# A change to a kernel

A Trainium2 kernel in raw Bass. Each change is traced through the code before it is run; then its result is given, and at the end why.

## The inputs

From the reference program:

~~~python
D_MODEL = 1024
BATCH = 1
SEQ = 256
DEPTH = 2
GRID_W = 64
CTX_LEN = 256
HEAD_DIM = 64
Q_BLOCK = 128
ROPE_THETA = 10000.0
EPS = 1e-6
MIX_HALF = D_MODEL // 2
NA_HEADS = MIX_HALF // HEAD_DIM
NA_WIN_R = 8
NA_WIN_C = 16
DA_VDIM = 2 * HEAD_DIM
DA_HEADS = MIX_HALF // DA_VDIM
GQA_Q_HEADS = MIX_HALF // HEAD_DIM
GQA_KV_HEADS = GQA_Q_HEADS // 4
HY_WIDTH = MIX_HALF
HY_EMB_DIM = 33
HY_FILTER_ORDER = 64
HY_FAST_DECAY = 0.3
HY_SLOW_DECAY = 1.5
HY_DECAY_TARGET = 1e-2
FFN_HIDDEN = ((8 * D_MODEL // 3 + 255) // 256) * 256
NA_WIDTH = NA_HEADS * HEAD_DIM
DA_QK_WIDTH = DA_HEADS * 2 * HEAD_DIM
DA_V_WIDTH = DA_HEADS * DA_VDIM
EVEN_IN = 3 * NA_WIDTH + 2 * DA_QK_WIDTH + DA_V_WIDTH
EVEN_MIX = NA_WIDTH + DA_V_WIDTH
GQA_Q_WIDTH = GQA_Q_HEADS * HEAD_DIM
GQA_KV_WIDTH = GQA_KV_HEADS * HEAD_DIM
ODD_IN = GQA_Q_WIDTH + 2 * GQA_KV_WIDTH + 3 * HY_WIDTH
ODD_MIX = GQA_Q_WIDTH + HY_WIDTH
N_EVEN = (DEPTH + 1) // 2
N_ODD = DEPTH // 2
F32 = jnp.float32
NSA_HEADS = 8
def setup_inputs(seed=0):
    out = dict(first_inputs(seed))
    for name, value in second_inputs(seed + 1).items():
        if name != "x":
            out[name + "_2"] = value
    return out
def setup_inputs(seed=0):
    import zlib
    import numpy as np
    out = dict(_drawn_inputs(seed))
    spreads = {}
    factors = {'na_q_gain': 6.885,
     'na_k_gain': 7.295,
     'na_rpb': 8.0,
     'da_q_gain': 4.63,
     'da_k_gain': 4.161,
     'da_lambda_k1': 4.857,
     'da_lambda_q2': 5.088,
     'da_lambda_k2': 8.0,
     'gqa_q_gain': 8.0,
     'gqa_k_gain': 8.0,
     'hy_freq': 6.996,
     'rel_bias_2': 4.897,
     'ev_mix_norm_2': 7.458,
     'nsa_q_norm_2': 8.0,
     'nsa_k_norm_2': 8.0,
     'nsa_cmp_pos_2': 8.0,
     'mla_cq_norm_2': 8.0,
     'mla_ckv_norm_2': 8.0,
     'mla_q_norm_2': 8.0,
     'mla_k_norm_2': 8.0,
     'ev_ffn_norm_2': 3.776,
     'od_ffn_norm_2': 23.208,
     'moe_b_router_2': 58.768,
     'od_mix_norm_2': 4.102}
    for name, (base, spread) in spreads.items():
        noise = np.random.default_rng([zlib.crc32(name.encode()), seed]).standard_normal(out[name].shape)
        drawn = base * np.exp(spread * noise) if base else spread * noise
        out[name] = jnp.asarray(drawn.astype(out[name].dtype))
    for name, factor in factors.items():
        out[name] = (out[name] * factor).astype(out[name].dtype)
    return out
~~~

## The kernel

This version passes the check below. Parts that the changes do not touch are left out, as marked.

~~~python
from contextlib import ExitStack
import math
import numpy as np
import concourse.bass as bass
from concourse import mybir
F32 = mybir.dt.float32
F32R = mybir.dt.float32r
ALU = mybir.AluOpType
ACT = mybir.ActivationFunctionType
AX = mybir.AxisListType
P = 128
D = 1024
KT = D // P
TOK = 256
TT = 2 * TOK
GRID_W = 64
HEAD = 64
EPS = 1e-6
FF = 2816
FT = FF // P
FE = 1408
ET = FE // P
NE = 8
N_CMP, CMP_STRIDE, CMP_BLOCK = 15, 16, 32
BUCKETS = 32
MLA_QK, MLA_NOPE, MLA_ROPE = 96, 64, 32
# ... lines 27 to 32 left out
RING = 3
ADA_RING = 5
SLOT = 22 * P
UNITS = 3
SWIGLUS = 3
# ... lines 38 to 49 left out
    ("mla_q", 1), ("mla_k", 1), ("eff_norm", 8), ("od_norm", 8), ("of_norm", 8), ("convw", 24),
    ("router", 64), ("brouter", 8),
]
# ... lines 53 to 59 stand in the diff
    at, out = 0, {}
    for name, n in table:
# ... lines 62 to 65 left out
CCOL, NCON = columns(CONSTS)
class Signal:
    def __init__(self, sem):
        self.sem, self.base = sem, 0
    def at(self, k):
        return self.sem, self.base + k
    def advance(self, n):
        self.base += n
class Chain:
    def __init__(self, sem):
        self.sem, self.base = sem, 0
    def step(self, eng, ins):
        ins.then_inc(self.sem, 1)
        self.base += 1
        eng.wait_ge(self.sem, self.base)
class Machine:
    def __init__(self, nc, stack, dram):
        self.nc, self.dram = nc, dram
        def sb(name, shape):
            return stack.enter_context(nc.sbuf_tensor(name, shape, F32))
        def signal(name):
            return Signal(stack.enter_context(nc.semaphore(name)))
        self.x = sb("x_resid", [P, KT, TT])
        self.h = sb("h_act", [P, KT, TT])
        self.ring = sb("ring", [P, RING, SLOT])
        self.bias = sb("bias", [P, 16 * TOK])
        self.par = sb("par", [P, NPAR])
# ... lines 93 to 98 stand in the diff
        self.sums_ready = signal("sums_ready")
        self.root_ready = signal("root_ready")
# ... lines 101 to 112 left out
        self.up_ready = signal("up_ready")
        self.conv_mid = signal("conv_mid")
# ... lines 115 to 120 stand in the diff
        self.down_added = signal("down_added")
        self.norm_square = signal("norm_square")
# ... lines 123 to 135 left out
        self.swiglu_ready = signal("swiglu_ready")
# ... lines 137 to 148 left out
        self.acts_high = signal("acts_high")
        self.acts_low = signal("acts_low")
        self.weights_high = signal("weights_high")
        self.weights_low = signal("weights_low")
        self.unit_done = signal("unit_done")
# ... lines 154 to 156 left out
        self.landed = [signal(f"chunk_landed{i}") for i in range(RING)]
        self.ada_landed = [signal(f"ada_landed{i}") for i in range(ADA_RING)]
        self.vstep = Chain(stack.enter_context(nc.semaphore("vector_step")))
        self.astep = Chain(stack.enter_context(nc.semaphore("scalar_step")))
# ... lines 161 to 164 left out
        self.chunk = 0
        self.scratch = ExitStack()
    def open_scratch(self):
        def sb(name, width):
            return self.scratch.enter_context(self.nc.sbuf_tensor(f"{name}{self.chunk}", [P, width], F32))
# ... lines 170 to 177 left out
    def c(self, name, i=0, n=None, rows=P):
        a, b = CCOL[name]
        return self.con[0:rows, a + i:(a + i + n) if n else b]
    def slot(self, k):
        return self.ring[:, (self.chunk + k) % RING, :]
    def wait_chunk(self, pe, k, turns=0):
        g = self.chunk + k
        pe.wait_ge(self.landed[g % RING].sem, 16 * (g // RING + 1 + turns))
# ... lines 186 to 188 left out
    def refill(self, sp, frees):
        for k, (signal, value) in enumerate(frees):
            if self.chunk + k + RING < len(self.order):
                sp.wait_ge(*signal.at(value))
                self.load_chunk(sp, self.chunk + k + RING)
def product_stage(m, items, frees):
    nc = m.nc
    with nc.Block(no_gpsimd_drain=True) as block:
# ... lines 197 to 230 left out
    with nc.Block(no_gpsimd_drain=True) as block:
# ... lines 232 to 267 left out
def project_stage(m, tiles, frees, ones, inv_width, clear=()):
# ... lines 269 to 273 left out
    side = m.scr[:, 6 * TT:8 * TT].rearrange("p (b t) -> p b t", b=2)
# ... lines 275 to 278 left out
    turned = [i for i in range(n) if tiles[i]["turn"]]
    nth = {i: k for k, i in enumerate(turned)}
    with nc.Block(no_gpsimd_drain=True) as block:
# ... lines 282 to 298 left out
                    tiles[i]["multiply"](pe, m.bank[i % 3]).then_inc(m.product_ready.sem, 1)
# ... lines 300 to 306 left out
                if i >= 3 and tiles[i - 3]["turn"]:
# ... lines 308 to 351 left out
                if 0 <= j < n and tiles[j]["turn"]:
# ... lines 353 to 379 left out
def attention_stage(m, units):
# ... lines 381 to 386 left out
    NB, NT, NS = 6, 3, 3
# ... lines 388 to 390 left out
    top, total, inverse = m.small[:, 0:2 * NB], m.small[:, 2 * NB:3 * NB], m.small[:, 3 * NB:4 * NB]
# ... lines 392 to 394 left out
    with nc.Block(no_gpsimd_drain=True) as block:
# ... lines 396 to 430 left out
        def _(act):
            for i in range(n_steps + 2):
                if i < n_steps:
                    for s in of_step[i]:
# ... lines 435 to 439 left out
                        src = probs[:, s % NB, 0:mp["n"]] if biased else score_bank(s)[:, 0:mp["n"]]
# ... lines 441 to 443 left out
                if i >= 2:
# ... lines 445 to 450 left out
                    act.activation(turned[0:size, j % NT, 0:len(keys) * P], turn_bank(j)[0:size, 0:len(keys) * P],
                                   ACT.Copy).then_inc(m.turned_copied.sem, 1)
        @block.vector
        def _(dve):
            def maximum(s):
# ... lines 456 to 460 left out
                if mp["bias"] is None:
                    dve.reduce_max(t, score_bank(s)[:, 0:mp["n"]], AX.X, negate=True).then_inc(m.max_ready.sem, 1)
# ... lines 463 to 465 left out
                ins = dve.tensor_tensor_reduce(probs[:, s % NB, 0:w], score_bank(s)[:, 0:w], mp["bias"], -1.0, BIG,
                                               ALU.add, ALU.min, first)
# ... lines 468 to 478 left out
                    ins = dve.tensor_scalar(diag[:, s % NB, :], m.c("ident"), inv, None, ALU.mult)
                else:
                    ins = dve.tensor_scalar(diag[:, s % NB, :], m.c("ident"), inv, mp["weight"], ALU.mult, ALU.mult)
                ins.then_inc(m.diag_ready.sem, 1)
            def copy_out(u):
# ... lines 484 to 486 left out
                dve.tensor_copy(units[u]["out"], out_bank(u)[lo_p:hi_p, 0:P]).then_inc(m.values_copied.sem, 1)
            ended = {max(j for j, (v, _) in enumerate(steps) if v == u): u for u in range(len(units))}
# ... lines 489 to 497 stand in the diff
                if i - 4 in ended:
                    copy_out(ended[i - 4])
# ... lines 500 to 515 left out
class Split:
    def __init__(self, m, stack, tag, hidden):
        def sb(name, shape, kind=F32R):
            return stack.enter_context(m.nc.sbuf_tensor(f"{name}_{tag}", shape, kind))
        self.m = m
        self.w_high, self.w_low = sb("w_high", [P, UNITS, FE]), sb("w_low", [P, UNITS, FE])
        self.h_high, self.h_low = sb("h_high", [P, KT, TOK]), sb("h_low", [P, KT, TOK])
        self.y_high, self.y_low = sb("y_high", [P, hidden, TOK]), sb("y_low", [P, hidden, TOK])
        self.silu = sb("silu", [P, SWIGLUS, TOK], F32)
        self.prod = sb("prod", [P, SWIGLUS, TOK], F32)
    def raw(self, u):
        width = self.width
        return self.m.slot(u // 2)[:, u % 2 * width:(u % 2 + 1) * width]
    def high(self, act, u):
        return act.activation(self.w_high[:, u % UNITS, 0:self.width], self.raw(u), ACT.Copy)
    def low(self, dve, u):
        return dve.tensor_tensor(self.w_low[:, u % UNITS, 0:self.width], self.raw(u),
                                 self.w_high[:, u % UNITS, 0:self.width].bitcast(F32), ALU.subtract)
    def multiply(self, pe, out, u, w0, high, low, start, stop):
        b = u % UNITS
        w = slice(w0 * P, (w0 + 1) * P)
        pe.matmul(out, self.w_high[:, b, w], high, start=start, stop=False)
        pe.matmul(out, self.w_high[:, b, w], low, start=False, stop=False)
        return pe.matmul(out, self.w_low[:, b, w], high, start=False, stop=stop)
def unit_width(u, ups):
    return D if u < ups else FE
def ffn_stage(m, name, seq, layer, gate):
    nc = m.nc
    t0, t1 = seq * TOK, (seq + 1) * TOK
    ups, units = 2 * FT, 2 * FT + 2 * KT
    tap = (lambda j, i: m.par[:, bass.ds(j * 3 + (PCOL["fcw"][0] + layer * 3 * FT + i), 1)])
    shift = (lambda j: m.par[:, bass.ds(j + (PCOL["fcb"][0] + layer * FT), 1)])
    hold = ExitStack()
# ... lines 549 to 552 left out
    with nc.Block(no_gpsimd_drain=True) as block:
# ... lines 554 to 587 left out
            def high(u, turns):
                if u % 2 == 0:
                    m.wait_chunk(act, u // 2, turns)
                if u >= UNITS:
                    act.wait_ge(*m.unit_done.at(2 * RING * turns + (u - UNITS + 1)))
                s.width = unit_width(u, ups)
                s.high(act, u).then_inc(m.weights_high.sem, 1)
# ... lines 595 to 631 left out
        def _(dve):
            def low(u, turns):
                dve.wait_ge(*m.weights_high.at(2 * RING * turns + (u + 1)))
                s.width = unit_width(u, ups)
                s.low(dve, u).then_inc(m.weights_low.sem, 1)
# ... lines 637 to 646 left out
            def hidden(j, turns):
                at, b = j + RING * turns, j % SWIGLUS
                y_high = s.y_high[:, bass.ds(at, 1), :].rearrange("p a t -> p (a t)")
                y_low = s.y_low[:, bass.ds(at, 1), :].rearrange("p a t -> p (a t)")
# ... lines 651 to 659 left out
            def body(j, turns):
# ... lines 661 to 666 left out
                if j == 0:
                    for k in range(KT):
                        dve.wait_ge(*m.acts_high.at(k + 1))
                        dve.tensor_tensor(s.h_low[:, k, :], m.h[:, k, t0:t1], s.h_high[:, k, :].bitcast(F32),
                                          ALU.subtract).then_inc(m.acts_low.sem, 1)
            def add(k):
                dve.wait_ge(*m.unit_done.at(ups + 2 * k + 2))
                add_residual(dve, m, m.bank[6 + k % 2], k, t0, gate and gate(k, seq)).then_inc(m.down_added.sem, 1)
# ... lines 675 to 688 left out
    for signal in (m.unit_done, m.weights_high, m.weights_low):
        signal.advance(units)
    for signal in (m.silu_ready, m.swiglu_ready, m.hidden_high, m.hidden_ready):
        signal.advance(FT)
    if layer is not None:
        for signal in (m.conv_mid, m.conv_half, m.conv_ready):
# ... lines 695 to 699 left out
def add_residual(dve, m, bank, k, t0, gate):
    x = m.x[:, k, t0:t0 + TOK]
    if gate is None:
        return dve.tensor_tensor(x, bank[:, 0:TOK], x, ALU.add)
    return dve.scalar_tensor_tensor(out=x, in0=bank[:, 0:TOK], scalar=gate, in1=x, op0=ALU.mult, op1=ALU.add)
def add_residuals(dve, m, bank, k, tokens, gate):
    for f in range(tokens // TOK):
        last = add_residual(dve, m, bank[:, f * TOK:(f + 1) * TOK], k, f * TOK, gate and gate(k, f))
    return last
def out_stage(m, y, tokens, gate):
    def item(k):
        def multiply(pe, bank):
            w = m.slot(k // 2)[:, k % 2 * D:(k % 2 + 1) * D]
            for j in range(KT):
                last = pe.matmul(bank[:, 0:tokens], w[:, j * P:(j + 1) * P], y[:, j, 0:tokens],
                                 start=(j == 0), stop=(j == KT - 1))
            return last
# ... lines 717 to 835 stand in the diff
    select = sc[0:8, 512:512 + NE * P].rearrange("p (e c) -> p e c", e=NE)
    router = m.p("router").rearrange("p (k e) -> p k e", k=KT)
    with nc.Block(no_gpsimd_drain=True) as block:
        @block.tensor
        def _(pe):
            for t in range(2):
                for k in range(KT):
# ... lines 843 to 848 stand in the diff
                                 start=True, stop=True)
            last.then_inc(m.route_pe.sem, 1)
# ... lines 851 to 860 left out
        def _(dve):
# ... lines 862 to 865 left out
            prio = m.c("prio").unsqueeze(1).to_broadcast([P, 2, 8])
            wide = lambda ap: ap.unsqueeze(2).to_broadcast([P, 2, 8])
            for i, src in enumerate((logit, rest)):
# ... lines 869 to 873 left out
                if i == 0:
                    m.vstep.step(dve, dve.scalar_tensor_tensor(out=rest, in0=hit[0], scalar=NEG, in1=logit,
                                                               op0=ALU.mult, op1=ALU.add))
# ... lines 877 to 882 stand in the diff
            m.vstep.step(dve, dve.tensor_tensor(w1, ratio, w0, ALU.mult))
# ... lines 884 to 889 stand in the diff
            for b in range(4):
                m.vstep.step(dve, dve.tensor_copy(m.bias[:, b * 512:(b + 1) * 512], m.bank[2 + b][:, :]))
            m.vstep.step(dve, dve.memset(m.bias[:, NE * TOK:NE * TOK + 512], 0.0))
# ... lines 893 to 895 left out
def setup_stage(m):
# ... lines 897 to 900 left out
    with nc.Block(no_gpsimd_drain=True) as block:
        @block.sync
        def _(sp):
            sp.dma_start(m.par[:, :], m.dram["par"]).then_inc(m.setup_dma.sem, 16)
            sp.dma_start(m.con[:, :], m.dram["con"]).then_inc(m.setup_dma.sem, 16)
            sp.dma_start(early, m.dram["early"]).then_inc(m.setup_dma.sem, 16)
            sp.dma_start(m.x[:, :, :].rearrange("p k t -> p (k t)"), m.dram["x"]).then_inc(m.setup_dma.sem, 16)
# ... lines 908 to 914 left out
        def _(act):
            act.wait_ge(*m.rpb_cleared.at(1))
            act.dma_start(pad[:, 48:79], m.dram["rpb"]).then_inc(m.rpb_loaded.sem, 16)
# ... lines 918 to 932 left out
            act.activation(silu_c, m.p("c").rearrange("p (k s) -> p k s", k=KT), ACT.Silu).then_inc(m.silu_c.sem, 1)
# ... lines 934 to 940 left out
        def _(pe):
# ... lines 942 to 945 left out
            pe.matmul(m.bank[6][:, 0:2], m.c("ones", rows=64), lam, start=True, stop=True).then_inc(m.setup_pe.sem, 1)
# ... lines 947 to 976 left out
    with nc.Block(no_gpsimd_drain=True) as block:
# ... lines 978 to 1021 left out
    def multiply(pe, bank):
        w = m.slot(k // 2)[:, k % 2 * D:(k % 2 + 1) * D]
        for j in range(KT):
            last = pe.matmul(bank[:, 0:tokens], w[:, j * P:(j + 1) * P], m.h[:, j, 0:tokens],
                             start=(j == 0), stop=(j == KT - 1))
        return last
# ... lines 1028 to 1031 left out
    def multiply(pe, bank):
        for k in range(KT):
            last = pe.matmul(bank[:, 0:width], m.h[:, k, t * P:(t + 1) * P], weights(k),
                             start=(k == 0), stop=(k == KT - 1))
        return last
# ... lines 1037 to 1051 left out
    turn = (m.c("rot64"), m.c("cos"), m.c("sin"), TOK)
# ... lines 1053 to 1068 left out
    units = []
# ... lines 1070 to 1091 left out
    with nc.Block(no_gpsimd_drain=True) as block:
# ... lines 1093 to 1114 left out
    for signal in (m.squares_ready, m.sums_ready, m.root_ready, m.tile_normed):
# ... lines 1116 to 1127 left out
    turn = (m.c("rot64"), m.c("cos"), m.c("sin"), TOK)
# ... lines 1129 to 1136 left out
        def conv(dve, bank, i=i):
# ... lines 1138 to 1147 left out
    units = []
# ... lines 1149 to 1160 left out
    sc = m.scr
# ... lines 1162 to 1170 left out
    with nc.Block(no_gpsimd_drain=True) as block:
# ... lines 1172 to 1221 left out
                step(dve.scalar_tensor_tensor(out=bwd[:, t, :], in0=m.bank[2 + 2 * t][:, :], scalar=m.c("row0", t, 1),
                                              in1=decay[:, t, :], op0=ALU.mult, op1=ALU.mult))
# ... lines 1224 to 1238 left out
    tmp = m.scr[:, 2048:3072].rearrange("p (i c) -> p i c", i=2)
    dft = m.slot(1)
    with nc.Block(no_gpsimd_drain=True) as block:
# ... lines 1242 to 1330 left out
        def spread(dve, bank, i=i):
# ... lines 1332 to 1344 left out
        def multiply(pe, bank):
            for j in range(16):
                w = m.slot(2 * s + j // 8)[:, j % 8 * TOK + i * P:j % 8 * TOK + (i + 1) * P]
                last = pe.matmul(bank[:, 0:2 * N_CMP], w, blocks[:, s, j, :, :].rearrange("p g c -> p (g c)"),
                                 start=(j == 0), stop=(j == 15))
            return last
# ... lines 1351 to 1359 left out
        def multiply(pe, bank):
            w = m.p("cw2v").rearrange("p (i c) -> p i c", i=2)
            for i in range(2):
                last = pe.matmul(bank[0:N_CMP, 0:64], hid[:, 1, i, g * N_CMP:(g + 1) * N_CMP], w[:, i, :],
                                 start=(i == 0), stop=(i == 1))
            return last
# ... lines 1366 to 1368 left out
            dve.tensor_scalar(gate_c[:, g, :], gate[:, g, :, 0], m.c("valid", g, 1), None, ALU.mult)
# ... lines 1370 to 1379 left out
        def multiply(pe, bank):
            for s in range(2):
                h = 2 * pair + s
                for i in range(2):
                    last = pe.matmul(bank[0:MLA_QK, s * TOK:(s + 1) * TOK], uq[:, i, h * MLA_QK:(h + 1) * MLA_QK],
                                     cq[:, i, :], start=(i == 0), stop=(i == 1))
            return last
        return multiply
    def key(pair):
        def multiply(pe, bank):
            for s in range(2):
                h = 2 * pair + s
                pe.matmul(bank[0:64, s * TOK:(s + 1) * TOK], uk[:, h * 64:(h + 1) * 64], ckv, start=True, stop=True)
                last = pe.matmul(bank[64:96, s * TOK:(s + 1) * TOK], m.c("ident", 0, 32, rows=32), kr,
                                 start=True, stop=True)
            return last
# ... lines 1396 to 1401 left out
        def multiply(pe, bank):
            return pe.matmul(bank[:, :], ckv[:, t * P:(t + 1) * P], uv, start=True, stop=True)
# ... lines 1404 to 1406 left out
    units = []
# ... lines 1408 to 1440 left out
    parts = [cq[:, 0, :], cq[:, 1, :], ckv]
    with nc.Block(no_gpsimd_drain=True) as block:
# ... lines 1443 to 1475 left out
        def multiply(pe, bank):
            for s, i in enumerate(tiles):
                w = m.slot(i // 2)[:, i % 2 * D:(i % 2 + 1) * D]
                for j in range(KT):
                    last = pe.matmul(bank[:, s * TOK:(s + 1) * TOK], w[:, j * P:(j + 1) * P], m.h[:, j, 0:TOK],
                                     start=(j == 0), stop=(j == KT - 1))
            return last
# ... lines 1483 to 1485 left out
        def convolve(dve, bank, k=k):
# ... lines 1487 to 1498 left out
        def gate(dve, bank, k=k):
# ... lines 1500 to 1509 left out
    with m.nc.Block(no_gpsimd_drain=True) as block:
# ... lines 1511 to 1516 left out
    with m.nc.Block(no_gpsimd_drain=True) as block:
# ... lines 1518 to 1529 left out
        def column(layer, part):
            return lambda k, f: m.mod[:, layer * 48 + part * 8 + k, f:f + 1]
# ... lines 1532 to 1567 left out
def constants():
    f = np.float32
    con = {n: np.zeros((P, b - a), f) for n, (a, b) in CCOL.items()}
# ... lines 1571 to 1590 left out
    con["mcos"][MLA_NOPE:MLA_QK] = np.tile(np.cos(ang).T, (2, 1))
    con["msin"][MLA_NOPE:MLA_QK] = np.tile(np.sin(ang).T, (2, 1))
# ... lines 1593 to 1601 left out
    con["zT"][:33] = np.concatenate([tl[None], np.cos(arg), -np.sin(arg)], 0)
    con["valid"][:] = (i[:, None] + np.array([0, P]) >= CMP_BLOCK - 1)
# ... lines 1604 to 1609 stand in the diff
    dist = TOK - 1 - np.arange(512)
    nf = np.maximum(dist, 16).astype(f)
# ... lines 1612 to 1638 left out
def lay_out(v):
    con, early, decay, dft = constants()
# ... lines 1641 to 1682 left out
    at = np.cumsum([0, 512] + [128] * 6 + [24, 256, 128, 32])
# ... lines 1684 to 1686 left out
    last = widen(np.concatenate([tiles(nckv)[0], moving(np.concatenate([ng, nkr], 1))], 1), 2048)
# ... lines 1688 to 1717 left out
        "down3": np.concatenate([pairs(tiles(w)) for w in v["moe_w_down_2"][0]]),
# ... lines 1719 to 1725 left out
    dram = {name: nc.dram_tensor(f"in_{name}", a.shape, F32, kind="ExternalInput").ap() for name, a in arrays.items()}
# ... lines 1727 to 1730 left out
~~~

## The check

Each version is built for the chip and then run in the instruction-level simulator with its race detector on. The run must end, and the outputs must be finite and agree with the reference within bounds. A version can fail by a data race, a semaphore race, a deadlock, NaN or inf, wrong values, a read of memory that it has not written, or a refusal by the build. The simulator fills memory that was never written with NaN and refuses most reads of bytes that still belong to an earlier tile.

## Change 1, to the kernel above

~~~diff
--- before.py
+++ after.py
@@ -53,7 +53,7 @@
 CONSTS = [
     ("ident", P), ("ones", P), ("ones64", P), ("ones96", P), ("rot64", P), ("rot96", P),
     ("cos", TOK), ("sin", TOK), ("mcos", TOK), ("msin", TOK), ("namask", GRID_W), ("causal", 2 * P),
-    ("zT", TOK), ("valid", 2), ("row0", 2), ("eps", 1), ("zero", TOK), ("prio", 8), ("fold", 2),
+    ("zT", TOK), ("valid", 2), ("row0", 2), ("eps", 1), ("iota", P), ("zero", TOK), ("prio", 8), ("fold", 2),
 ]
 EARLY = [("onehot", 512), ("tabmask", 512)]
 def columns(table):
@@ -93,6 +93,9 @@
         self.con = sb("con", [P, NCON])
         self.mod = sb("mod", [P, 96, 2])
         self.small = sb("small", [P, 96])
+        self.routing = sb("routing", [P, 6 * (NE + 1)])
+        self.most = stack.enter_context(nc.sbuf_tensor("most", [P, 1], mybir.dt.int32))
+        self.zeros = self.bias[:, NE * TOK:NE * TOK + 512]
         self.bank = [stack.enter_context(nc.psum_tensor(f"bank{i}", [P, 512], F32)) for i in range(8)]
         self.product_ready = signal("product_ready")
         self.squares_ready = signal("squares_ready")
@@ -115,6 +118,18 @@
         self.conv_ready = signal("conv_ready")
         self.silu_ready = signal("silu_ready")
         self.share_ready = signal("share_ready")
+        self.mask_ready = signal("mask_ready")
+        self.ranks_ready = signal("ranks_ready")
+        self.tokens_turned = signal("tokens_turned")
+        self.tokens_copied = signal("tokens_copied")
+        self.tokens_moved = signal("tokens_moved")
+        self.place_ready = signal("place_ready")
+        self.gathered = signal("gathered")
+        self.hidden_turned = signal("hidden_turned")
+        self.shared_ready = signal("shared_ready")
+        self.shared_turned = signal("shared_turned")
+        self.back_copied = signal("back_copied")
+        self.out_copied = signal("out_copied")
         self.hidden_high = signal("hidden_high")
         self.hidden_ready = signal("hidden_ready")
         self.down_ready = signal("down_ready")
@@ -489,9 +504,9 @@
             for i in range(n_steps + 4):
                 if i < n_steps:
                     for s in of_step[i]:
-                        maximum(s)
                         if s >= 2:
                             scale(s - 2)
+                        maximum(s)
                 elif i == n_steps:
                     scale(n_maps - 2)
                     scale(n_maps - 1)
@@ -717,119 +732,350 @@
         return [k // 2] if k % 2 == 0 else [], multiply, "vector", \
             lambda dve, bank: add_residuals(dve, m, bank, k, tokens, gate)
     product_stage(m, [item(k) for k in range(KT)], [2 * c + 2 for c in range(KT // 2)])
+CHUNKS = ET + KT // 2
+UPS = 2 * ET
+EXPERT_UNITS = 2 * CHUNKS
+BUFFERS = 3
 def expert_stage(m):
-    nc = m.nc
-    per = ET + KT // 2
-    ups, units = 2 * ET, 2 * per
-    share = m.bias[:, 0:NE * TOK].rearrange("p (e t) -> p e t", e=NE)
-    hold = ExitStack()
-    s = Split(m, hold, "experts", ET)
-    swiglu_bank = lambda j: m.bank[j % SWIGLUS]
-    zeros = m.bias[:, NE * TOK:NE * TOK + 512]
-    total = lambda k: m.bank[4 + k // 2][:, k % 2 * TOK:(k % 2 + 1) * TOK]
-    def earlier(eng, signal, e, j):
-        eng.wait_ge(*signal.at(e * ET + (j - (1 if j < 2 else 2))))
-    with nc.Block(no_gpsimd_drain=True) as block:
+    few, many = ExitStack(), ExitStack()
+    own = Own(m, few)
+    few.close()
+    every = Split(m, many, "experts", ET)
+    many.close()
+    with m.nc.Block(no_gpsimd_drain=True) as block:
         @block.sync
         def _(sp):
-            def refill(e, k):
-                sp.wait_ge(*m.weights_low.at(e * units + (2 * k + 2)))
-                q, ahead = (k + RING) % per, (k + RING) // per
-                src = (m.dram["up3"][bass.ds(e * ET + (ahead * ET + q), 1)] if q < ET
-                       else m.dram["down3"][bass.ds(e * (KT // 2) + (ahead * KT // 2 + q - ET), 1)])
-                w = 2048 if q < ET else SLOT
-                b = (m.chunk + k) % RING
-                sp.dma_start(m.ring[:, b, 0:w], src.rearrange("a p w -> p (a w)")).then_inc(m.landed[b].sem, 16)
-            with sp.Fori(0, NE - 1) as e:
-                for k in range(per):
-                    refill(e, k)
-            for k in range(per - RING):
-                refill(NE - 1, k)
+            most = sp.value_load(m.most[0:1, 0:1], min_val=0, max_val=TOK)
+            with sp.If(most < P + 1):
+                expert_loads(m, sp, 1)
+            with sp.If(most > P):
+                expert_loads(m, sp, 2)
         @block.tensor
         def _(pe):
-            for b in range(4, 8):
-                pe.matmul(m.bank[b][:, :], m.c("ident"), zeros, start=True, stop=False)
-            for k in range(KT):
-                pe.wait_ge(*m.acts_low.at(k + 1))
-            with pe.Fori(0, NE) as e:
-                for j in range(ET):
-                    earlier(pe, m.swiglu_ready, e, j)
-                    for half in range(2):
-                        pe.wait_ge(*m.weights_low.at(e * units + (2 * j + half + 1)))
-                        for k in range(KT):
-                            last = s.multiply(pe, swiglu_bank(j)[:, half * TOK:(half + 1) * TOK], 2 * j + half, k,
-                                              s.h_high[:, k, :], s.h_low[:, k, :], k == 0, k == KT - 1)
-                        last.then_inc(m.unit_done.sem, 1)
-                for k in range(KT):
-                    pe.wait_ge(*m.weights_low.at(e * units + (ups + k + 1)))
-                    for j in range(ET):
-                        if k == 0:
-                            pe.wait_ge(*m.hidden_ready.at(e * ET + (j + 1)))
-                        last = s.multiply(pe, total(k), ups + k, j, s.y_high[:, j, :], s.y_low[:, j, :], False, False)
-                    last.then_inc(m.unit_done.sem, 1)
-            for b in range(4, 8):
-                last = pe.matmul(m.bank[b][:, :], m.c("ident"), zeros, start=False, stop=True)
-            last.then_inc(m.down_ready.sem, 1)
+            most = pe.value_load(m.most[0:1, 0:1], min_val=0, max_val=TOK)
+            with pe.If(most < P + 1):
+                own_tensor(m, own, pe)
+            with pe.If(most > P):
+                dense_tensor(m, every, pe)
         @block.scalar
         def _(act):
-            for k in range(KT):
-                act.activation(s.h_high[:, k, :], m.h[:, k, 0:TOK], ACT.Copy).then_inc(m.acts_high.sem, 1)
-            with act.Fori(0, NE) as e:
-                for u in range(units):
-                    act.wait_ge(*m.unit_done.at(e * units + (u - UNITS + 1)))
-                    if u >= 4 and u % 2 == 0 and u < ups + 4:
-                        j = u // 2 - 2
-                        earlier(act, m.swiglu_ready, e, j)
-                        act.activation(s.silu[:, j % SWIGLUS, :], swiglu_bank(j)[:, 0:TOK], ACT.Silu)\
-                           .then_inc(m.silu_ready.sem, 1)
-                    if u % 2 == 0:
-                        m.wait_chunk(act, u // 2, e * (per // RING))
-                    s.width = unit_width(u, ups)
-                    s.high(act, u).then_inc(m.weights_high.sem, 1)
+            most = act.value_load(m.most[0:1, 0:1], min_val=0, max_val=TOK)
+            with act.If(most < P + 1):
+                own_scalar(m, own, act)
+            with act.If(most > P):
+                dense_scalar(m, every, act)
         @block.vector
         def _(dve):
+            most = dve.value_load(m.most[0:1, 0:1], min_val=0, max_val=TOK)
+            with dve.If(most < P + 1):
+                own_vector(m, own, dve)
+            with dve.If(most > P):
+                dense_vector(m, every, dve)
+def expert_loads(m, sp, parts):
+    def refill(e, k):
+        sp.wait_ge(*m.weights_low.at(e * (CHUNKS * parts) + (k + 1) * parts))
+        q, ahead = (k + RING) % CHUNKS, (k + RING) // CHUNKS
+        src = (m.dram["up3"][bass.ds(e * ET + (ahead * ET + q), 1)] if q < ET
+               else m.dram["down3"][bass.ds(e * (KT // 2) + (ahead * KT // 2 + q - ET), 1)])
+        w = 2048 if q < ET else SLOT
+        b = (m.chunk + k) % RING
+        sp.dma_start(m.ring[:, b, 0:w], src.rearrange("a p w -> p (a w)")).then_inc(m.landed[b].sem, 16)
+    with sp.Fori(0, NE - 1) as e:
+        for k in range(CHUNKS):
+            refill(e, k)
+    for k in range(CHUNKS - RING):
+        refill(NE - 1, k)
+def total(m, k):
+    return m.bank[4 + k // 2][:, k % 2 * TOK:(k % 2 + 1) * TOK]
+def dense_bank(m, j):
+    return m.bank[j % SWIGLUS]
+def earlier(m, eng, signal, e, j):
+    eng.wait_ge(*signal.at(e * ET + (j - (1 if j < 2 else 2))))
+def dense_tensor(m, s, pe):
+    for b in range(4, 8):
+        pe.matmul(m.bank[b][:, :], m.c("ident"), m.zeros, start=True, stop=False)
+    for k in range(KT):
+        pe.wait_ge(*m.acts_low.at(k + 1))
+    with pe.Fori(0, NE) as e:
+        for j in range(ET):
+            earlier(m, pe, m.swiglu_ready, e, j)
+            for half in range(2):
+                pe.wait_ge(*m.weights_low.at(e * EXPERT_UNITS + (2 * j + half + 1)))
+                for k in range(KT):
+                    last = s.multiply(pe, dense_bank(m, j)[:, half * TOK:(half + 1) * TOK], 2 * j + half, k,
+                                      s.h_high[:, k, :], s.h_low[:, k, :], k == 0, k == KT - 1)
+                last.then_inc(m.unit_done.sem, 1)
+        for k in range(KT):
+            pe.wait_ge(*m.weights_low.at(e * EXPERT_UNITS + (UPS + k + 1)))
+            for j in range(ET):
+                if k == 0:
+                    pe.wait_ge(*m.hidden_ready.at(e * ET + (j + 1)))
+                last = s.multiply(pe, total(m, k), UPS + k, j, s.y_high[:, j, :], s.y_low[:, j, :], False, False)
+            last.then_inc(m.unit_done.sem, 1)
+    for b in range(4, 8):
+        last = pe.matmul(m.bank[b][:, :], m.c("ident"), m.zeros, start=False, stop=True)
+    last.then_inc(m.down_ready.sem, 1)
+def dense_scalar(m, s, act):
+    for k in range(KT):
+        act.activation(s.h_high[:, k, :], m.h[:, k, 0:TOK], ACT.Copy).then_inc(m.acts_high.sem, 1)
+    with act.Fori(0, NE) as e:
+        for u in range(EXPERT_UNITS):
+            act.wait_ge(*m.unit_done.at(e * EXPERT_UNITS + (u - UNITS + 1)))
+            if u >= 4 and u % 2 == 0 and u < UPS + 4:
+                j = u // 2 - 2
+                earlier(m, act, m.swiglu_ready, e, j)
+                act.activation(s.silu[:, j % SWIGLUS, :], dense_bank(m, j)[:, 0:TOK], ACT.Silu)\
+                   .then_inc(m.silu_ready.sem, 1)
+            if u % 2 == 0:
+                m.wait_chunk(act, u // 2, e * (CHUNKS // RING))
+            s.width = unit_width(u, UPS)
+            s.high(act, u).then_inc(m.weights_high.sem, 1)
+def dense_vector(m, s, dve):
+    share = m.bias[:, 0:NE * TOK].rearrange("p (e t) -> p e t", e=NE)
+    for k in range(KT):
+        dve.wait_ge(*m.acts_high.at(k + 1))
+        dve.tensor_tensor(s.h_low[:, k, :], m.h[:, k, 0:TOK], s.h_high[:, k, :].bitcast(F32),
+                          ALU.subtract).then_inc(m.acts_low.sem, 1)
+    with dve.Fori(0, NE) as e:
+        for u in range(EXPERT_UNITS):
+            if u >= 4 and u % 2 == 0 and u < UPS + 4:
+                j = u // 2 - 2
+                b = j % SWIGLUS
+                dve.wait_ge(*m.silu_ready.at(e * ET + (j + 1)))
+                dve.tensor_tensor(s.silu[:, b, :], s.silu[:, b, :],
+                                  share[:, bass.ds(e, 1), :].rearrange("p a t -> p (a t)"), ALU.mult)\
+                   .then_inc(m.share_ready.sem, 1)
+                dve.wait_ge(*m.share_ready.at(e * ET + (j + 1)))
+                dve.tensor_tensor(s.prod[:, b, :], s.silu[:, b, :], dense_bank(m, j)[:, TOK:TT], ALU.mult)\
+                   .then_inc(m.swiglu_ready.sem, 1)
+                dve.wait_ge(*m.swiglu_ready.at(e * ET + (j + 1)))
+                dve.tensor_copy(s.y_high[:, j, :], s.prod[:, b, :]).then_inc(m.hidden_high.sem, 1)
+                dve.wait_ge(*m.hidden_high.at(e * ET + (j + 1)))
+                dve.tensor_tensor(s.y_low[:, j, :], s.prod[:, b, :], s.y_high[:, j, :].bitcast(F32),
+                                  ALU.subtract).then_inc(m.hidden_ready.sem, 1)
+            dve.wait_ge(*m.weights_high.at(e * EXPERT_UNITS + (u + 1)))
+            s.width = unit_width(u, UPS)
+            s.low(dve, u).then_inc(m.weights_low.sem, 1)
+    dve.wait_ge(*m.down_ready.at(1))
+    for k in range(KT):
+        add_residual(dve, m, total(m, k), k, 0, None)
+class Own:
+    def __init__(self, m, stack):
+        def sb(name, shape, kind=F32R):
+            return stack.enter_context(m.nc.sbuf_tensor(f"own_{name}", shape, kind))
+        self.m = m
+        self.w_high, self.w_low = sb("w_high", [P, 2 * BUFFERS, FE]), sb("w_low", [P, 2 * BUFFERS, FE])
+        self.x_high, self.x_low = sb("x_high", [P, KT, P]), sb("x_low", [P, KT, P])
+        self.y_high, self.y_low = sb("y_high", [P, ET, P]), sb("y_low", [P, ET, P])
+        self.tokens = sb("tokens", [P, 2, D], F32)
+        self.out = m.h[:, :, TOK:TOK + P]
+        rest = m.bias[:, NE * TOK + 512:]
+        self.place = rest[:, 0:256].rearrange("p (t c) -> p t c", t=2)
+        self.shared = rest[:, 256:512].rearrange("p (t c) -> p t c", t=2)
+        self.back = rest[:, 512:768]
+        self.silu = rest[:, 768:1152].rearrange("p (b t) -> p b t", b=3)
+        self.prod = rest[:, 1152:1536].rearrange("p (b t) -> p b t", b=3)
+    def chunk_out(self, c):
+        return self.m.bank[(0, 1, 3)[c % 3]][:, 0:256]
+    def side(self, n):
+        return self.m.bank[2][:, 0:n]
+    def raw(self, c, width):
+        return self.m.slot(c)[:, 0:2 * width].rearrange("p (a w) -> p a w", a=2)
+    def parts(self, c, width):
+        b = 2 * (c % BUFFERS)
+        return self.w_high[:, b:b + 2, 0:width], self.w_low[:, b:b + 2, 0:width]
+def own_tensor(m, s, pe):
+    def gather(c):
+        for i in range(4):
+            k = 4 * c + i
+            for t in range(2):
+                last = pe.matmul(s.side(512)[:, i * P:(i + 1) * P], s.tokens[:, t, k * P:(k + 1) * P],
+                                 s.place[:, t, :], start=(t == 0), stop=(t == 1))
+        last.then_inc(m.gathered.sem, 1)
+    def product(c, high, low, k):
+        w_high, w_low = (w[:, :, k * P:(k + 1) * P] for w in s.parts(c, FE))
+        out = s.chunk_out(c).rearrange("p (a c) -> p a c", a=2)
+        pe.matmul(out, high, w_high, start=(k == 0), stop=False)
+        pe.matmul(out, low, w_high, start=False, stop=False)
+        return pe.matmul(out, high, w_low, start=False, stop=(k == (KT if c < ET else ET) - 1))
+    def turn(e, j):
+        pe.wait_ge(*m.swiglu_ready.at(e * ET + (j + 1)))
+        if j == 0:
+            pe.wait_ge(*m.back_copied.at(e + 1))
+        else:
+            pe.wait_ge(*m.hidden_ready.at(e * ET + j))
+        pe.transpose(s.side(P), s.prod[:, j % 3, :], m.c("ident")).then_inc(m.hidden_turned.sem, 1)
+    def scatter():
+        for k in range(KT):
+            last = pe.matmul(total(m, k), s.out[:, k, :], s.back, start=False, stop=False)
+        return last
+    for b in range(4):
+        for i in range(4):
+            last = pe.transpose(m.bank[b][:, i * P:(i + 1) * P],
+                                m.h[:, b % 2 * 4 + i, b // 2 * P:(b // 2 + 1) * P], m.c("ident"))
+        last.then_inc(m.tokens_turned.sem, 1)
+    for b in range(4, 8):
+        pe.matmul(m.bank[b][:, :], m.c("ident"), m.zeros, start=True, stop=False)
+    pe.wait_ge(*m.tokens_copied.at(2))
+    pe.wait_ge(*m.tokens_moved.at(2))
+    for c in range(ET, ET + 3):
+        last = pe.matmul(s.chunk_out(c), m.c("ident"), m.zeros[:, 0:256], start=True, stop=True)
+    last.then_inc(m.tokens_turned.sem, 1)
+    pe.wait_ge(*m.place_ready.at(1))
+    gather(0)
+    pe.wait_ge(*m.acts_low.at(1))
+    gather(1)
+    pe.wait_ge(*m.acts_low.at(2))
+    pe.matmul(s.side(256), m.c("ident"), m.zeros[:, 0:256], start=True, stop=True).then_inc(m.shared_turned.sem, 1)
+    with pe.Fori(0, NE) as e:
+        pe.wait_ge(*m.acts_low.at(2 * e + 2))
+        for j in range(ET):
+            pe.wait_ge(*m.weights_low.at(e * CHUNKS + (j + 1)))
+            if j < 3:
+                pe.wait_ge(*m.out_copied.at(4 * e + (2 + j)))
+            else:
+                pe.wait_ge(*m.swiglu_ready.at(e * ET + (j - 2)))
             for k in range(KT):
-                dve.wait_ge(*m.acts_high.at(k + 1))
-                dve.tensor_tensor(s.h_low[:, k, :], m.h[:, k, 0:TOK], s.h_high[:, k, :].bitcast(F32),
-                                  ALU.subtract).then_inc(m.acts_low.sem, 1)
-            with dve.Fori(0, NE) as e:
-                for u in range(units):
-                    if u >= 4 and u % 2 == 0 and u < ups + 4:
-                        j = u // 2 - 2
-                        b = j % SWIGLUS
-                        dve.wait_ge(*m.silu_ready.at(e * ET + (j + 1)))
-                        dve.tensor_tensor(s.silu[:, b, :], s.silu[:, b, :],
-                                          share[:, bass.ds(e, 1), :].rearrange("p a t -> p (a t)"), ALU.mult)\
-                           .then_inc(m.share_ready.sem, 1)
-                        dve.wait_ge(*m.share_ready.at(e * ET + (j + 1)))
-                        dve.tensor_tensor(s.prod[:, b, :], s.silu[:, b, :], swiglu_bank(j)[:, TOK:TT], ALU.mult)\
-                           .then_inc(m.swiglu_ready.sem, 1)
-                        dve.wait_ge(*m.swiglu_ready.at(e * ET + (j + 1)))
-                        dve.tensor_copy(s.y_high[:, j, :], s.prod[:, b, :]).then_inc(m.hidden_high.sem, 1)
-                        dve.wait_ge(*m.hidden_high.at(e * ET + (j + 1)))
-                        dve.tensor_tensor(s.y_low[:, j, :], s.prod[:, b, :], s.y_high[:, j, :].bitcast(F32),
-                                          ALU.subtract).then_inc(m.hidden_ready.sem, 1)
-                    dve.wait_ge(*m.weights_high.at(e * units + (u + 1)))
-                    s.width = unit_width(u, ups)
-                    s.low(dve, u).then_inc(m.weights_low.sem, 1)
-            dve.wait_ge(*m.down_ready.at(1))
-            for k in range(KT):
-                add_residual(dve, m, total(k), k, 0, None)
-    hold.close()
-    for signal in (m.silu_ready, m.share_ready, m.swiglu_ready, m.hidden_high, m.hidden_ready):
-        signal.advance(NE * ET)
-    for signal in (m.unit_done, m.weights_high, m.weights_low):
-        signal.advance(NE * units)
-    m.acts_high.advance(KT)
-    m.acts_low.advance(KT)
-    m.down_ready.advance(1)
-    m.chunk += NE * per
+                last = product(j, s.x_high[:, k, :], s.x_low[:, k, :], k)
+            last.then_inc(m.unit_done.sem, 1)
+            if j >= 2:
+                turn(e, j - 2)
+            if j == 5:
+                pe.wait_ge(*m.out_copied.at(4 * e + 4))
+                pe.wait_ge(*m.back_copied.at(e + 1))
+                scatter()
+        for d in range(4):
+            if d == 1:
+                pe.wait_ge(*m.place_ready.at(e + 2))
+                gather(0)
+            if d == 2:
+                pe.wait_ge(*m.acts_low.at(2 * e + 3))
+                gather(1)
+            if d == 3:
+                pe.wait_ge(*m.shared_ready.at(e + 1))
+                pe.wait_ge(*m.acts_low.at(2 * e + 4))
+                for t in range(2):
+                    last = pe.transpose(s.side(256)[:, t * P:(t + 1) * P], s.shared[:, t, :], m.c("ident"))
+                last.then_inc(m.shared_turned.sem, 1)
+            pe.wait_ge(*m.weights_low.at(e * CHUNKS + (ET + d + 1)))
+            if d < 3:
+                pe.wait_ge(*m.swiglu_ready.at(e * ET + (ET - 2 + d)))
+            else:
+                pe.wait_ge(*m.out_copied.at(4 * e + 5))
+            for j in range(ET):
+                if d == 0:
+                    if j in (2, 6):
+                        turn(e, ET - 2 + j // 6)
+                    pe.wait_ge(*m.hidden_ready.at(e * ET + (j + 1)))
+                last = product(ET + d, s.y_high[:, j, :], s.y_low[:, j, :], j)
+            last.then_inc(m.unit_done.sem, 1)
+    pe.wait_ge(*m.out_copied.at(4 * NE + 4))
+    pe.wait_ge(*m.back_copied.at(NE + 1))
+    scatter()
+    for b in range(4, 8):
+        last = pe.matmul(m.bank[b][:, :], m.c("ident"), m.zeros, start=False, stop=True)
+    last.then_inc(m.down_ready.sem, 1)
+def own_scalar(m, s, act):
+    def tokens_high(n, c):
+        act.wait_ge(*m.gathered.at(n + 1))
+        act.activation(s.x_high[:, 4 * c:4 * c + 4, :], s.side(512).rearrange("p (a t) -> p a t", a=4), ACT.Copy)\
+           .then_inc(m.acts_high.sem, 1)
+    def take_out(d):
+        act.activation(s.out[:, 2 * d:2 * d + 2, :], s.chunk_out(ET + d).rearrange("p (a t) -> p a t", a=2), ACT.Copy)\
+           .then_inc(m.out_copied.sem, 1)
+    def take_back(n):
+        act.wait_ge(*m.shared_turned.at(n + 1))
+        act.activation(s.back, s.side(256), ACT.Copy).then_inc(m.back_copied.sem, 1)
+    for b in range(2, 4):
+        act.wait_ge(*m.tokens_turned.at(b + 1))
+        act.activation(s.tokens[:, b // 2, b % 2 * 512:(b % 2 + 1) * 512], m.bank[b][:, :], ACT.Copy)\
+           .then_inc(m.tokens_copied.sem, 1)
+    act.wait_ge(*m.tokens_turned.at(5))
+    take_out(0)
+    tokens_high(0, 0)
+    with act.Fori(0, NE) as e:
+        for c in range(CHUNKS):
+            act.wait_ge(*m.unit_done.at(e * CHUNKS + (c - BUFFERS + 1)))
+            if c < 3:
+                take_out(c + 1)
+            if c == 0:
+                tokens_high(2 * e + 1, 1)
+            if c == 1:
+                take_back(e)
+            if c >= 3 and c - 3 < ET:
+                j = c - 3
+                act.activation(s.silu[:, j % 3, :], s.chunk_out(j)[:, 0:P], ACT.Silu).then_inc(m.silu_ready.sem, 1)
+            if c == CHUNKS - 1:
+                take_out(0)
+                tokens_high(2 * e + 2, 0)
+            m.wait_chunk(act, c, e * (CHUNKS // RING))
+            width = D if c < ET else FE
+            act.activation(s.parts(c, width)[0], s.raw(c, width), ACT.Copy).then_inc(m.weights_high.sem, 1)
+    for d in range(1, 4):
+        act.wait_ge(*m.unit_done.at(NE * CHUNKS - 3 + d))
+        take_out(d)
+    take_back(NE)
+def own_vector(m, s, dve):
+    column = lambda what, t, e: m.routing[:, bass.ds(e + (2 * what + t) * (NE + 1), 1)]
+    def places(e):
+        for t in range(2):
+            last = dve.tensor_scalar(s.place[:, t, :], m.c("iota"), column(2, t, e), column(0, t, e),
+                                     ALU.is_equal, ALU.mult)
+        last.then_inc(m.place_ready.sem, 1)
+    def tokens_low(n, c):
+        dve.wait_ge(*m.acts_high.at(n + 1))
+        dve.tensor_tensor(s.x_low[:, 4 * c:4 * c + 4, :], s.side(512).rearrange("p (a t) -> p a t", a=4),
+                          s.x_high[:, 4 * c:4 * c + 4, :].bitcast(F32), ALU.subtract).then_inc(m.acts_low.sem, 1)
+    def hidden(e, j):
+        dve.wait_ge(*m.hidden_turned.at(e * ET + (j + 1)))
+        dve.tensor_copy(s.y_high[:, j, :], s.side(P)).then_inc(m.hidden_high.sem, 1)
+        dve.wait_ge(*m.hidden_high.at(e * ET + (j + 1)))
+        dve.tensor_tensor(s.y_low[:, j, :], s.side(P), s.y_high[:, j, :].bitcast(F32), ALU.subtract)\
+           .then_inc(m.hidden_ready.sem, 1)
+    places(0)
+    for b in range(2):
+        dve.wait_ge(*m.tokens_turned.at(b + 1))
+        dve.tensor_copy(s.tokens[:, 0, b * 512:(b + 1) * 512], m.bank[b][:, :]).then_inc(m.tokens_moved.sem, 1)
+    tokens_low(0, 0)
+    with dve.Fori(0, NE) as e:
+        for c in range(CHUNKS):
+            if c == 0:
+                tokens_low(2 * e + 1, 1)
+            if c >= 3 and c - 3 < ET:
+                j = c - 3
+                dve.wait_ge(*m.silu_ready.at(e * ET + (j + 1)))
+                dve.tensor_tensor(s.prod[:, j % 3, :], s.silu[:, j % 3, :], s.chunk_out(j)[:, P:2 * P], ALU.mult)\
+                   .then_inc(m.swiglu_ready.sem, 1)
+            if 5 <= c < CHUNKS - 2:
+                hidden(e, c - 5)
+            if c == CHUNKS - 2:
+                for j in range(c - 5, ET):
+                    hidden(e, j)
+            if c == CHUNKS - 6:
+                places(e + 1)
+            if c == CHUNKS - 5:
+                for t in range(2):
+                    last = dve.tensor_scalar(s.shared[:, t, :], m.c("iota"), column(2, t, e), column(1, t, e),
+                                             ALU.is_equal, ALU.mult)
+                last.then_inc(m.shared_ready.sem, 1)
+            if c == CHUNKS - 1:
+                tokens_low(2 * e + 2, 0)
+            dve.wait_ge(*m.weights_high.at(e * CHUNKS + (c + 1)))
+            width = D if c < ET else FE
+            w_high, w_low = s.parts(c, width)
+            dve.tensor_tensor(w_low, s.raw(c, width), w_high.bitcast(F32), ALU.subtract).then_inc(m.weights_low.sem, 1)
+    dve.wait_ge(*m.down_ready.at(1))
+    for k in range(KT):
+        add_residual(dve, m, total(m, k), k, 0, None)
 def route_stage(m):
     nc = m.nc
     sc = m.scr
     logit = sc[:, 0:16].rearrange("p (t e) -> p t e", t=2)
     hit = [sc[:, 16 + 16 * i:32 + 16 * i].rearrange("p (t e) -> p t e", t=2) for i in range(2)]
-    rest, tmp, weight = (sc[:, 48 + 16 * i:64 + 16 * i].rearrange("p (t e) -> p t e", t=2) for i in range(3))
+    rest, tmp = (sc[:, 48 + 16 * i:64 + 16 * i].rearrange("p (t e) -> p t e", t=2) for i in range(2))
+    chosen, weight, rank = (m.routing[:, :].rearrange("p (w t e) -> p w t e", w=3, t=2)[:, i, :, 0:NE] for i in range(3))
+    before = sc[:, 1600:1600 + P]
+    count = sc[:, 1800:1801]
     top, pick = sc[:, 96:100].rearrange("p (i t) -> p i t", i=2), sc[:, 100:104].rearrange("p (i t) -> p i t", i=2)
     gap, ratio, one, w0, w1 = (sc[:, 104 + 2 * i:106 + 2 * i] for i in range(5))
     turned = sc[0:8, 128:384]
@@ -843,6 +1089,13 @@
                     last = pe.matmul(m.bank[0][:, t * 8:t * 8 + 8], m.h[:, k, t * P:(t + 1) * P], router[:, k, :],
                                      start=(k == 0), stop=(k == KT - 1))
             last.then_inc(m.route_pe.sem, 1)
+            pe.wait_ge(*m.mask_ready.at(1))
+            pe.matmul(m.bank[6][:, 0:8], before, chosen[:, 0, :], start=True, stop=True)
+            pe.matmul(m.bank[6][:, 8:16], m.c("ones"), chosen[:, 0, :], start=True, stop=False)
+            pe.matmul(m.bank[6][:, 8:16], before, chosen[:, 1, :], start=False, stop=True)
+            for t in range(2):
+                last = pe.matmul(m.bank[7][:, 0:8], m.c("ones"), chosen[:, t, :], start=(t == 0), stop=(t == 1))
+            last.then_inc(m.ranks_ready.sem, 1)
             pe.wait_ge(*m.route_dve.at(2))
             for t in range(2):
                 last = pe.matmul(m.bank[1][0:8, t * P:(t + 1) * P], weight[:, t, :], m.c("ident"),
@@ -877,6 +1130,9 @@
             dve.tensor_tensor(gap, top[:, 1, :], top[:, 0, :], ALU.subtract).then_inc(m.route_dve.sem, 1)
             m.vstep.step(dve, dve.tensor_copy(select, m.c("ident", 0, 8, rows=8).unsqueeze(2)
                                               .to_broadcast([8, NE, P])))
+            m.vstep.step(dve, dve.tensor_scalar(before, m.c("causal", P, P), 0.0, None, ALU.is_lt))
+            m.vstep.step(dve, dve.memset(m.routing[:, :], 0.0))
+            dve.tensor_tensor(chosen, hit[0], hit[1], ALU.add).then_inc(m.mask_ready.sem, 1)
             dve.wait_ge(*m.tok_norm.at(1))
             m.vstep.step(dve, dve.tensor_scalar(one, ratio, 1.0, None, ALU.add))
             m.vstep.step(dve, dve.reciprocal(w0, one))
@@ -884,6 +1140,10 @@
             m.vstep.step(dve, dve.tensor_tensor(tmp, hit[0], wide(w0), ALU.mult))
             m.vstep.step(dve, dve.tensor_tensor(hit[1], hit[1], wide(w1), ALU.mult))
             dve.tensor_tensor(weight, tmp, hit[1], ALU.add).then_inc(m.route_dve.sem, 1)
+            dve.wait_ge(*m.ranks_ready.at(1))
+            m.vstep.step(dve, dve.tensor_copy(rank, m.bank[6][:, 0:16].rearrange("p (t e) -> p t e", t=2)))
+            m.vstep.step(dve, dve.reduce_max(count, m.bank[7][:, 0:8], AX.X))
+            m.vstep.step(dve, dve.tensor_copy(m.most[:, :], count))
             dve.wait_ge(*m.route_pe.at(2))
             dve.tensor_copy(turned, m.bank[1][0:8, 0:TOK]).then_inc(m.route_dve.sem, 1)
             dve.wait_ge(*m.route_pe.at(3))
@@ -1604,6 +1864,7 @@
     con["row0"][:] = 1
     con["row0"][0, 0] = 0
     con["eps"][:] = EPS
+    con["iota"][:] = i
     con["prio"][:] = np.arange(8, 0, -1)
     con["fold"][:] = (i[:, None] % 32 == np.arange(2)[None, :])
     early = np.zeros((P, 1024), f)
~~~

### Trace

1. Hunks in diff order.
 - `CONSTS` gains `iota` (128 columns).
 - `Machine` gains `routing` [P,54], int32 `most` and view `zeros`, plus twelve signals.
 - `attention_stage` swaps `maximum(s)` and `scale(s - 2)`.
 - `expert_stage` becomes two branches on `most`. `Own` and `Split` overlay each other, and the closing `advance` calls go.
 - `dense_*` restates the old code. `own_*` uses banks 0, 1, 3 for chunks, bank 2 as side and banks 4 to 7 as totals.
 - `route_stage` adds `chosen`, `rank`, `before`, `count` and banks 6 and 7. `constants` fills `iota`.

2. Space. `Own` takes 2·33792 + 2·4096 + 2·5632 + 8192 = 95232 B per partition. The dense `Split` with hidden 22 in `ffn_stage` takes 33792 + 16384 + 45056 + 6144 = 101376 B. If the surrounding state is the same, `Own` sets no new peak, and permanent growth is 512 + 216 + 4 = 732 B. The slices of `rest` end at 1536, which is 4096 - 2560. No overflow is visible.

3. Can the attention swap deadlock? `scale(s - 2)` needs the exponent of s-2, whose maximum was issued earlier. With two maps per step, the scalar queue reaches that exponent after turned copies of older steps, whose scales are already issued. The printed lines give no cycle.

4. Routing. Who writes `chosen` before PE reads it? The memset is stepped, then `hit[0] + hit[1]` increments `mask_ready`, and PE waits for 1. Column 8 of each group stays zero, so `places(8)` is defined. `rank` waits for `ranks_ready`. Bank 6 runs its two groups one after the other, so the second start clears only the bits of a finished group; the Trainium skill's PSUM page says bits are cleared, not data. `most` is stepped. The triangle in `causal` columns 128 to 255 is left out; `before` is right if it masks key above query.

5. Own values. Tokens are transposed h: bank b holds t = b//2 and features from (b%2)·512, matching both copies. `place` is (iota == rank)·chosen. A chunk gives [slot, 2·128], and silu takes 0:128 and the product 128:256. `scatter` contracts slots of `out` with `back`. The shapes agree, and each operand sits in a memory its engine may reach.

6. Chunk banks. Chunks 11, 12, 13, 14 use banks 3, 0, 1, 3. At e=0, j=0 waits `out_copied` 2 (bank 0 read by `take_out(1)`), j=1 waits 3 and j=2 waits 4. j=3 waits `swiglu_ready` 1, so bank 0's product was read. d=0 waits 9, d=1 waits 10, d=2 waits 11, and d=3 waits `out_copied` 5, which is `take_out(0)` off bank 3. These accesses are ordered.

7. Could `prod[j % 3]` be overwritten while PE reads it? At c=6 the vector writes prod 3, and `hidden(0)` at c=5 already waited for `hidden_turned` 1. At c=13 it writes prod 10 after `hidden(7)` at c=12. Silu 3 follows unit 3, which waited for `swiglu_ready` 1. Both rings hold.

8. Bank 2. `turn(e, 0)` waits `back_copied` e+1, and later turns wait for `hidden_ready` e·11+j. `gather(0)` at d=1 follows `hidden_ready` e·11+11. `gather(1)` waits `acts_low` 2e+3. The transposes at d=3 wait `acts_low` 2e+4. Every reuse is guarded, so the open question is whether every target is reached.

9. Middle trip, e=3, d=3: PE wants `acts_low` 10. The vector's `tokens_low(2e + 2, 0)` at c=14 gives 9, and the next trip's `tokens_low(2·4 + 1, 1)` at c=0 gives 10. That needs `tokens_high(9, 1)`, which waits for unit chunk 12 and `gathered` 10; both come from d=1 and d=2, already issued. It proceeds, but only with help from trip e+1.

10. Last trip, e=7. `tokens_low(0, 0)` before the loop increments once. Inside, each of 8 trips calls it at c=0 and at c=14, so 16 more. The last index is n = 16, and the final `acts_low` is base + 17.
 - At the loop head PE wants 2·7+2 = 16: met.
 - At d=2 it wants 17: met by c=14.
 - At d=3 it wants `pe.wait_ge(*m.acts_low.at(2 * e + 4))`, which is 18.

11. Does anything after the loops supply the 18th? The scalar tail is `take_out(1..3)` and `take_back(NE)`, with no `tokens_high`. The vector tail begins with `dve.wait_ge(*m.down_ready.at(1))`, with no `tokens_low`. `dense_vector` is the only other expert-stage code that increments `acts_low`, and it is in the other branch.
 - PE therefore never issues its last chunk. `unit_done` stays at 119, so the scalar's `take_out(3)`, wanting 120, also stops.
 - `down_ready` is PE's last increment, so the vector stops as well.
 - The base shifts increment and target alike and cannot make up one.

12. Are the other tail targets met? `place_ready` 9 comes from `places(8)`. `out_copied` is 1 + 32 + 3 = 36 = 4·8+4, and `back_copied` 8 + 1 = 9. These match, so only `acts_low` is one short.

13. Which branch runs? `own_*` runs when `most` is at most 128. Two choices for 256 tokens over 8 experts average 64 each. `moe_b_router_2` is scaled by 58.768, which may skew the counts, and the drawn values are not printed. Above 128 the dense branch keeps the old waits and targets and would finish. Its missing `advance` calls matter only to a later user of those signals, and no such user is printed.

14. Forecast. The ordering and the arithmetic of the compact path otherwise hold. If the busiest expert has at most 128 tokens, which the average suggests, PE stops for ever at e=7, d=3 on every schedule, at count 17 against 18. The remaining doubt is that skewed routing selects the dense branch.

Verdict before the run: it deadlocks (chance of passing: 14 in 100).

### Result

The version deadlocked.

~~~text
DeadlockException: Deadlock detected!
simulate(): machine quiescent with 19 timeline(s) still parked — deadlock:
  core 0 I-15108: parked on SemWait { wait: SyncWait { sync_type: semaphore, id: 165, ant_name: Some("acts_low"), wait_mode: sem_ge_reg, wait_value: None, wait_reg: Some("PE_tmp_15105") }, receive_overhead_ns: 29 }
  core 0 I-16288: parked on SemWait { wait: SyncWait { sync_type: semaphore, id: 168, ant_name: Some("unit_done"), wait_mode: sem_ge_imm, wait_value: Some(360), wait_reg: None }, receive_overhead_ns: 8 }
  core 0 I-16779: parked on SemWait { wait: SyncWait { sync_type: semaphore, id: 135, ant_name: Some("down_ready"), wait_mode: sem_ge_imm, wait_value: Some(1), wait_reg: None }, receive_overhead_ns: 7 }
[cut]
~~~

## Trying a fix

Steps 10 and 11 found this: `acts_low` is the wait for its 18th increment at e=7, d=3; `unit_done` 360 is `take_out(3)`'s 120 over base 240, and `down_ready` 1 is the vector tail. The message is cut. The tails must supply that increment, because the wait protects bank 2.

~~~diff
--- before.py
+++ after.py
@@ -1015,4 +1015,6 @@
         act.wait_ge(*m.unit_done.at(NE * CHUNKS - 3 + d))
         take_out(d)
+        if d == 1:
+            tokens_high(2 * NE + 1, 1)
     take_back(NE)
 def own_vector(m, s, dve):
@@ -1065,4 +1067,5 @@
             w_high, w_low = s.parts(c, width)
             dve.tensor_tensor(w_low, s.raw(c, width), w_high.bitcast(F32), ALU.subtract).then_inc(m.weights_low.sem, 1)
+    tokens_low(2 * NE + 1, 1)
     dve.wait_ge(*m.down_ready.at(1))
     for k in range(KT):
~~~

`gather(1)` at e=7, d=2 gives `gathered` 18 before PE's last `acts_low` wait, so the scalar's 18th `acts_high` and the vector's 18th `acts_low` can both follow, with `take_out(3)` after them. `place_ready`, `out_copied` and `back_copied` already match. No space is added. The remaining risk is a value or race fault behind the deadlock, for example in the left-out `causal` layout; success is likely. Chance of passing: 87 in 100.

The patched version passed the check.

The passing run confirms that both tail calls supply the missing increment and that no second fault shows; the patched version was not run on a chip. The patch cures the fault, undoes nothing and adds one scalar copy and one vector subtraction on data no product uses. The two hunks were tested only together. "The tails must supply" is too strong, and so is its reason: in the last trip of the failing version nothing reads the second gather, so the wait for 18 guards no read there. Peeling that trip and leaving out both its second gather and its wait for 18 should also do; this was not run. Base 240 is likely, as it rests on left-out calls.

## Why change 1 failed

A wait for a count above every increment that can still arrive never ends; this follows from the code's counts. The Trainium skill's page on debugging hangs names unsatisfiable semaphore waits as a cause, so a chip taking this branch would hang too (not run). Before the change, PE waited for `acts_low` only ahead of its expert loop, for the `KT` increments that the vector made there, so no trip needed its successor.

The trace in hindsight. The forecast was right. Steps 10 and 11 decided it, and recounting confirms them, along with the counts in steps 9 and 12. The result settles step 13's doubt about the branch: PE is parked on `acts_low` with a register value, as inside the loop of `own_tensor`, while `dense_tensor` waits for it only outside its loop. Step 3 rested on left-out lines for the order of the exponents, and step 4 on the unseen contents of `causal`; the patched version passed with both as they were.

To carry over. When a loop consumes work that the next trip's start finishes, total the increments after the last trip, tail included, and compare them with the largest wait target, for every semaphore used that way.
